# A change to a kernel

A Trainium2 kernel in raw Bass. Each change is traced through the code before it is run; then its result is given, and at the end why.

## The inputs

From the reference program:

~~~python
D_MODEL = 1024
BATCH = 1
SEQ = 256
DEPTH = 2
N_MIXERS = 2
PLE_DIM = 256
FFN_HIDDEN = ((8 * D_MODEL // 3 + 255) // 256) * 256
DA_HEADS = 8
DA_HEAD_DIM = D_MODEL // (2 * DA_HEADS)
Q_BLOCK = 128
NA_HEADS = 16
NA_HEAD_DIM = D_MODEL // NA_HEADS
GRID_W = 64
NA_KR = 8
NA_KC = 16
NORM_EPS = 1e-6
SUBLN_EPS = 1e-5
N_EVEN = (DEPTH + 1) // 2
N_ODD = DEPTH // 2
HEAD_DIM = 64
CONV_W = 3
A_W = D_MODEL // 2
B_W = D_MODEL - A_W
POOL_WINDOWS = (2, 4, 8, 16)
N_POOL = len(POOL_WINDOWS)
POOL_G = B_W // N_POOL
EV_IN_W = 3 * A_W + B_W
MIX_W = A_W + B_W
H_FOX = D_MODEL // (2 * HEAD_DIM)
H_MOBA = D_MODEL // (2 * HEAD_DIM)
H_ATT = H_FOX + H_MOBA
ATT_W = H_ATT * HEAD_DIM
OD_IN_W = 3 * ATT_W + H_FOX
ATTN_SCALE = HEAD_DIM ** -0.5
FOX_Q_BLOCK = 128
MOBA_BLOCK = 256
MOBA_TOPK = 3
MOBA_Q_CHUNK = 32
T5_BUCKETS = 32
T5_MAX_DIST = 128
FORGET_BIAS_INIT = 2.0
D_FF = 2816
RMS_EPS = 1e-6
_drawn_inputs = setup_inputs
def setup_inputs(seed=0):
    out = dict(first_inputs(seed))
    for name, value in second_inputs(seed + 1).items():
        if name != "x":
            out[name + "_2"] = value
    return out
def setup_inputs(seed=0):
    import zlib
    import numpy as np
    out = dict(_drawn_inputs(seed))
    spreads = {}
    factors = {'norm_ple': 5.121,
     'da_lambda_k1': 8.0,
     'da_lambda_q2': 8.0,
     'na_b_qkv': 3.552,
     'ffn_conv_b_2': 7.629}
    for name, (base, spread) in spreads.items():
        noise = np.random.default_rng([zlib.crc32(name.encode()), seed]).standard_normal(out[name].shape)
        drawn = base * np.exp(spread * noise) if base else spread * noise
        out[name] = jnp.asarray(drawn.astype(out[name].dtype))
    for name, factor in factors.items():
        out[name] = (out[name] * factor).astype(out[name].dtype)
    return out
~~~

## The kernel

This version passes the check below. Parts that the changes do not touch are left out, as marked.

~~~python
from contextlib import ExitStack
import numpy as np
import concourse.bass as bass
from concourse import mybir
F32 = mybir.dt.float32
F32R = mybir.dt.float32r
ALU = mybir.AluOpType
ACT = mybir.ActivationFunctionType
X = mybir.AxisListType.X
P = 128
D = 1024
S = 256
KT = D // P
TT = S // P
FFN = 2816
FT = FFN // P
HEADS = 16
PAIRS = HEADS // 2
# ... lines 19 to 22 left out
RING = 3
CHUNK = KT * 256
NORM_EPS = 1e-6
# ... lines 26 to 35 left out
    for layer in (0, 1):
# ... lines 37 to 49 left out
    return plan, start, tindex, at
PLAN, START, TINDEX, NCHUNKS = make_plan()
COUNT = {name: n for name, _, n in PLAN}
# ... lines 53 to 65 stand in the diff
        def sb(name, shape, dt=F32, c=ctx):
            return c.enter_context(nc.sbuf_tensor(name, shape, dt))
        def sem(name):
            return ctx.enter_context(nc.semaphore(name))
# ... lines 70 to 73 left out
        hn = sb("hn", [P, TT, D])
        xhi = sb("xhi", [P, KT, S], F32R)
        xlo = sb("xlo", [P, KT, S], F32R)
        gam = sb("gam", [P, 2, D])
        vbias = sb("vbias", [P, D])
        praw = sb("praw", [P, 2, S])
        phi = sb("phi", [P, 2, S], F32R)
        plo = sb("plo", [P, 2, S], F32R)
        col = sb("col", [P, NCOLS])
# ... lines 83 to 88 stand in the diff
        ostat = sb("ostat", [P, 3, PAIRS, TT])
        half = sb("half", [P, 16])
# ... lines 91 to 98 left out
        ctx.enter_context(nc.sbuf_tensor("bias_region", [P, HEADS * 6 * GRID_W], F32))
        with ExitStack() as c:
            hidhi = sb("hidhi", [P, FT, S], F32R, c)
            hidlo = sb("hidlo", [P, FT, S], F32R, c)
# ... lines 103 to 107 left out
            prob = sb("prob", [P, 4, TT * S], F32, c)
# ... lines 109 to 125 left out
        region = max(2 * FT * S + 6 * S, 16 * S + TT * D + 6 * TT * S + 16 * S)
        ctx.enter_context(nc.sbuf_tensor("mix_region", [P, region], F32))
        bank = [ctx.enter_context(nc.psum_tensor(f"bank{b}", [P, 512], F32)) for b in range(8)]
        w_in = [sem(f"w_in{i}") for i in range(RING)]
# ... lines 130 to 136 stand in the diff
        const_in = sem("const_in")
        gam_in = [sem(f"gam_in{i}") for i in range(2)]
# ... lines 139 to 152 left out
        ssq = sem("ssq")
        rstd_ok = sem("rstd_ok")
        hn_ok = sem("hn_ok")
        h_ok = sem("h_ok")
        tr_x = sem("tr_x")
        x_hi = sem("x_hi")
        x_lo = sem("x_lo")
# ... lines 160 to 199 left out
        ident = cst[:, C_ID:C_ID + P]
# ... lines 201 to 209 left out
        def tbank(t, n, proj=False):
            return bank[(0 if proj else 4) + 2 * t + n]
# ... lines 212 to 232 left out
        def _(sp):
            for t in range(TT):
                sp.dma_start(h[:, t, :], w["x"][t * P:(t + 1) * P, :]).then_inc(x_in, 16)
            for name, kind, n in PLAN:
                for i in range(n):
# ... lines 238 to 241 left out
                    if name[:3] == "ffn":
                        dst = [slot8(raw, c)[:, :, P * a:P * (a + 1)] for a in range(2)]
                    elif kind == "F":
                        dst = [slot8(raw, c)[:, 4 * a:4 * (a + 1), :] for a in range(2)]
                    else:
                        dst = [slot2(raw, c)[:, a:a + 1, :] for a in range(2)]
# ... lines 248 to 254 stand in the diff
        def _(gp):
            steps = [0]
            def link(ins):
                steps[0] += 1
                ins.then_inc(g_step, 1)
                gp.wait_ge(g_step, steps[0])
            gp.dma_start(cst[:], consts).then_inc(const_in, 16)
            gp.dma_start(col[:], cols).then_inc(const_in, 16)
            def load_gamma(n):
                gp.dma_start(gam[:, n % 2, :], w["gammas"][n].partition_broadcast(P)
                             ).then_inc(gam_in[n % 2], 16)
# ... lines 266 to 275 left out
            def load_neighbourhood():
# ... lines 277 to 280 left out
                gp.wait_ge(rpb_copied, 16)
                for r in range(2):
                    for m in range(6):
                        src = bass.AP(tensor=rpb_dram.tensor, offset=(m - 2 - r + 7) * width + 15,
# ... lines 285 to 303 stand in the diff
                    load_gamma(1)
                    gp.dma_start(lamv[:], w["lam"].partition_broadcast(P)).then_inc(lam_in, 16)
                    load_p(0)
                    gp.dma_start(vbias[:], w["v_bias"].partition_broadcast(P)
                                 ).then_inc(vbias_in, 16)
                    load_neighbourhood()
                    for j in range(PAIRS):
# ... lines 311 to 313 left out
                        nc.gpsimd.tensor_tensor(ostat[:, 2, j, :], ostat[:, 1, j, :],
                                                half[:, 0:2], ALU.pow).then_inc(o_rstd, 1)
                    gp.wait_ge(nab_in, 16 * 12)
                    view = nab[:].rearrange("p h (m c) -> p (h m) c", c=GRID_W)
                    mask = colmask.unsqueeze(1).to_broadcast([P, HEADS * 6, GRID_W])
                    nc.gpsimd.tensor_tensor(view, view, mask, ALU.add).then_inc(nab_ok, 1)
                rstd(NORM[f"ffn{layer}"])
                rstd(NORM[f"ple{layer}"])
# ... lines 322 to 329 stand in the diff
            gp.dma_start(pw[:], w["pool_w"].rearrange("g c d -> c g d")).then_inc(ev_in, 16)
            gp.dma_start(icnt[:], evconst).then_inc(ev_in, 16)
            link(nc.gpsimd.memset(pool[:, :, :, 0:16], 0.0))
            gp.wait_ge(copied, COPY_BASE["ev"] + 2)
            at = 0
            for level in range(4):
                n, to = 1 << level, 2 if at == 1 else 1
# ... lines 337 to 368 left out
        def _(ac):
            steps = [0]
            def link(ins):
                steps[0] += 1
                ins.then_inc(a_step, 1)
                ac.wait_ge(a_step, steps[0])
            def split(c):
                if c >= NCHUNKS:
                    return
                ac.wait_ge(w_in[c % RING], 32 * (c // RING + 1))
                if c >= RING:
                    ac.wait_ge(w_used, c - RING + 1)
                nc.scalar.copy(whi[:, c % RING, :], raw[:, c % RING, :]).then_inc(w_hi, 1)
            def split_p(layer):
                ac.wait_ge(p_in, 16 * (layer + 1))
# ... lines 384 to 408 stand in the diff
                ac.wait_ge(w_used, c + 1)
                if name == "qk1":
                    if i == 0:
                        ac.wait_ge(cst_ok, 1)
                    for f in range(2):
                        to = qk_tile(i) + f
                        ins = nc.scalar.activation(qkT[:, to, :], src[:, f * S:(f + 1) * S],
                                                   ACT.Identity, bias=pcol(COL_BQK + to),
                                                   scale=0.125 if i % 2 == 0 else 1.0)
# ... lines 418 to 430 left out
            def t_splits(name, skip=1):
                for i in range(COUNT[name] - skip):
                    split(START[name] + i + RING)
            def attention(a):
# ... lines 435 to 444 left out
                def take_T(u):
                    k = TR_BASE[a] + u
                    ac.wait_ge(prob_tr, k + 1)
                    if k >= 2:
                        ac.wait_ge(pv_out, k - 1)
                    n = 512 if a < 2 else 384
                    nc.scalar.copy(probT[:, k % 2, 0:n], bank[6][:, 0:n]).then_inc(probT_ok, 1)
# ... lines 452 to 457 left out
                def take_o(j):
                    if a == 0:
                        if j == 0:
                            ac.wait_ge(cst_ok, 1)
                        ac.wait_ge(o_tr, j + 1)
                        nc.scalar.activation(ohi[a][:, j, :], bank[6][:, 0:S], ACT.Copy,
                                             scale=pcol(COL_SUBLN)).then_inc(mix_hi, 1)
                    else:
                        ac.wait_ge(pv_out, TR_BASE[a] + 2 * j + 2)
                        nc.scalar.copy(ohi[a][:, j, :], bank[7][:, 0:S]).then_inc(mix_hi, 1)
                qk = ATTENTIONS[a][0]
                for s in range(STEPS):
                    u = s - 4
                    if a == 0:
                        if s % 2 == 0 and s >= 8:
# ... lines 473 to 485 stand in the diff
                        if s < 16:
                            copy_out(qk, s // 2)
                        if s < STEPS - 1:
                            split(START[qk] + s // 2 + RING)
            def ffn(layer):
# ... lines 491 to 496 left out
                for j in range(FT):
# ... lines 498 to 511 left out
                    else:
                        nc.scalar.activation(act[:, j % 3, :], b[:, 0:S], ACT.Silu
                                             ).then_inc(silu_ok, 1)
                        if j:
# ... lines 516 to 522 stand in the diff
            for layer in range(2):
# ... lines 524 to 547 stand in the diff
            ac.wait_ge(ya_ok, 1)
            nc.scalar.copy(xhi[:, 0:4, :], ya[:]).then_inc(mix_hi, 1)
            ac.wait_ge(pool_out, 4)
            for g in range(4):
# ... lines 552 to 562 stand in the diff
            link(nc.scalar.activation(osb_f(prob)[0], fb, ACT.Abs, bias=pcol(COL_BF)))
            link(nc.scalar.activation(osb_f(prob)[0], osb_f(prob)[0], ACT.Exp, scale=-1.0))
            nc.scalar.activation(osb_f(prob)[0], osb_f(prob)[0], ACT.Ln, bias=1.0
# ... lines 566 to 575 stand in the diff
            def link(ins):
                steps[0] += 1
                ins.then_inc(d_step, 1)
                ve.wait_ge(d_step, steps[0])
            def split(c):
                if c >= NCHUNKS:
                    return
                ve.wait_ge(w_hi, c + 1)
                nc.vector.tensor_tensor(wlo[:, c % RING, :], raw[:, c % RING, :],
                                        whi[:, c % RING, :].bitcast(F32), ALU.subtract
                                        ).then_inc(w_lo, 1)
            def split_p(layer):
# ... lines 588 to 615 stand in the diff
                sub = hi[:, 4 * i:4 * i + 4, t * P:(t + 1) * P].bitcast(F32)
                if scale is None:
# ... lines 618 to 642 stand in the diff
                            ins = nc.vector.tensor_tensor(to, tbank(t, n)[:],
                                                          vbias[:, n * 512:(n + 1) * 512], ALU.add)
# ... lines 645 to 647 left out
            def attention(a):
                base, units = SC_BASE[a], UNITS
# ... lines 650 to 683 left out
                def link_free(ins, k):
                    ins.then_inc(sc_free, 1)
                    ve.wait_ge(sc_free, k + 1)
                def normalise(u):
                    ve.wait_ge(exp_ok, base + u + 1)
# ... lines 689 to 702 stand in the diff
                    else:
                        for t in range(TT):
                            off, n = span(a, t)
# ... lines 706 to 717 left out
                def lo_out(j):
                    ve.wait_ge(mix_hi, MIX_BASE[ATTENTIONS[a][1]] + j + 1)
                    if a == 0:
                        ins = nc.vector.scalar_tensor_tensor(
                            out=olo[a][:, j, :], in0=bank[6][:, 0:S], scalar=pcol(COL_SUBLN),
                            in1=ohi[a][:, j, :].bitcast(F32), op0=ALU.mult, op1=ALU.subtract)
                    else:
                        ins = nc.vector.tensor_tensor(olo[a][:, j, :], bank[7][:, 0:S],
                                                      ohi[a][:, j, :].bitcast(F32), ALU.subtract)
                    ins.then_inc(mix_lo, 1)
                if a == 0:
                    ve.wait_ge(lam_exp, 1)
                    link(nc.vector.tensor_tensor(tiny[:, 61:62], tiny[:, 59:60], tiny[:, 58:59],
                                                 ALU.subtract))
                    link(nc.vector.tensor_scalar(tiny[:, 60:61], tiny[:, 61:62], -LAM_INIT, None,
# ... lines 733 to 748 stand in the diff
            def ffn(layer):
                name = f"ffn{layer}"
                conv = layer >= 2
                c0, base = START[name], FT * layer
                def lo(j):
                    ve.wait_ge(hid_hi, base + j + 1)
# ... lines 755 to 757 left out
                for j in range(FT):
# ... lines 759 to 771 left out
                    ve.wait_ge(silu_ok, base + j + 1)
                    if j >= 3:
                        ve.wait_ge(hid_lo, base + j - 2)
                    nc.vector.tensor_tensor(mul[:, j % 3, :], act[:, j % 3, :], b[:, S:2 * S],
                                            ALU.mult).then_inc(mul_ok, 1)
                    if j and not conv:
# ... lines 778 to 784 stand in the diff
                    out=onrm[:, 0, i * DH:(i + 1) * DH], in0=lamv[:, 2 * i, :],
                    in1=lamv[:, 2 * i + 1, :], scale=1.0, scalar=0.0, op0=ALU.mult, op1=ALU.add,
                    accum_out=tiny[:, 56 + i:57 + i])
                ins.then_inc(lam_sum, 1)
            split_p(0)
            for layer in range(2):
                qk, vn, wo = f"qk{layer}", f"v{layer}", f"wo{layer}"
                t_splits(vn)
# ... lines 793 to 817 stand in the diff
            link(nc.vector.tensor_tensor(cval[:], z[:, 4:8, :], z[:, 8:12, :], ALU.mult))
            for tap in range(3):
                for i in range(4):
# ... lines 821 to 824 left out
                    else:
                        ins = nc.vector.scalar_tensor_tensor(
# ... lines 827 to 836 left out
            ve.wait_ge(mix_hi, MIX_BASE["evout"] + 1)
            nc.vector.tensor_tensor(xlo[:, 0:4, :], ya[:], xhi[:, 0:4, :].bitcast(F32),
                                    ALU.subtract).then_inc(mix_lo, 1)
            ve.wait_ge(mix_hi, MIX_BASE["evout"] + 2)
            for g in range(4):
                ins = nc.vector.scalar_tensor_tensor(
# ... lines 843 to 855 stand in the diff
            lg, mn = osb_f(prob)
            link(nc.vector.tensor_scalar(mn, bank[cf % RING][:, 0:S], pcol(COL_BF), 0.0, ALU.add,
# ... lines 858 to 867 left out
                                  ).then_inc(f_ok, 1)
            t_splits("v3")
# ... lines 870 to 896 stand in the diff
                c = START[name] + i
                hi, lo = slot8(whi, c), slot8(wlo, c)
                pe.wait_ge(w_lo, c + 1)
                dst, cs = bank[c % RING][:, f * S:(f + 1) * S], slice(f * P, (f + 1) * P)
                for k in range(KT):
# ... lines 902 to 905 left out
                    ins = mm(dst, lo[:, k, cs], xhi[:, k, :], start=False, stop=(k == KT - 1))
                if last:
                    ins.then_inc(w_used, 1)
# ... lines 909 to 915 stand in the diff
                ts = slice(t * P, (t + 1) * P)
# ... lines 917 to 922 stand in the diff
                    for n in range(2):
                        mm(tbank(t, n, proj)[:], ah[:, k, ts], lo[:, kk, n * 512:(n + 1) * 512],
# ... lines 925 to 947 stand in the diff
                        pe.wait_ge(copied, COPY_BASE[name] + i - RING + 1)
                    f_chunk(name, i, norm_name if i == 0 else None)
            def ffn(layer, norm_name):
                for j in range(FT):
# ... lines 952 to 961 stand in the diff
                def scores(u):
                    j, m = u // 2, u % 2
                    rows = slice(DH * m, DH * (m + 1))
# ... lines 965 to 978 left out
                def transposes(u):
                    k = TR_BASE[a] + u
                    pe.wait_ge(prob_ok, k + 1)
                    if k >= 1:
                        pe.wait_ge(probT_ok, k)
                    if a == 0 and u >= 1:
                        pe.wait_ge(mix_lo, u)
                    src = prob[:, (2 * u if a == 0 else u) % 4, :]
                    for kt in range(TT):
                        for t in range(TT):
                            off, n = span(a, t)
                            if kt * P >= n:
                                continue
                            ins = nc.tensor.transpose(bank[6][:, tcol(a, kt, t):
                                                              tcol(a, kt, t) + P],
                                                      src[:, off + kt * P:off + (kt + 1) * P],
                                                      ident)
                    ins.then_inc(prob_tr, 1)
# ... lines 997 to 1027 left out
                for s in range(STEPS):
# ... lines 1029 to 1034 left out
                        scores(u)
                    if a == 0:
                        if s % 2 == 0 and s >= 8:
# ... lines 1038 to 1045 stand in the diff
                        f_tile(qk, s // 2, s % 2, s % 2 == 1)
                    else:
                        i = (s - 16) // 2
                        if s == 16:
                            pe.wait_ge(copied, COPY_BASE[qk] + 8)
                        pe.wait_ge(mix_lo, MIX_BASE[wo] + 2 * i + 2)
                        t_piece(wo, i, s % 2, ohi[a], olo[a], proj=True)
# ... lines 1053 to 1073 stand in the diff
            for g in range(4):
                pe.wait_ge(pool_ok, g + 1)
                if g == 0:
                    pe.wait_ge(ev_in, 32)
# ... lines 1078 to 1094 stand in the diff
    return (t * S, S) if a < 2 else ((0, P) if t == 0 else (P, S))
def tcol(a, kt, t):
    return kt * S + t * P if a < 2 or kt == 0 else S
# ... lines 1098 to 1110 left out
    diag = np.where(p[None, :] <= p[:, None], 0.0, MASKED)
# ... lines 1112 to 1170 left out
    for layer, (qkv, wo) in enumerate((("da_w_qkv", "da_w_o"), ("na_w_qkv", "na_w_o"))):
# ... lines 1172 to 1176 left out
    for layer in (2, 3):
# ... lines 1178 to 1186 left out
~~~

## The check

Each version is built for the chip and then run in the instruction-level simulator with its race detector on. The run must end, and the outputs must be finite and agree with the reference within bounds. A version can fail by a data race, a semaphore race, a deadlock, NaN or inf, wrong values, a read of memory that it has not written, or a refusal by the build. The simulator fills memory that was never written with NaN and refuses most reads of bytes that still belong to an earlier tile.

## Change 1, to the kernel above

~~~diff
--- before.py
+++ after.py
@@ -53,13 +53,18 @@
 NORMS = ("mix0", "ffn0", "ple0", "mix1", "ffn1", "ple1", "mid", "mix2", "ffn2", "mix3", "ffn3",
          "final")
 NORM = {name: n for n, name in enumerate(NORMS)}
+MID = NORM["mid"]
+def place(n, t):
+    return 2 * MID + 2 * t + n - MID if n in (MID, MID + 1) else 2 * n + t
 XNORM = {name: n for n, name in enumerate(m for m in NORMS if m != "mid")}
 UNITS = 2 * PAIRS
 SC_BASE = (0, UNITS, 2 * UNITS)
 TR_BASE = (0, PAIRS, PAIRS + UNITS)
+STEPS = 2 * (8 + 4)
+TAKE_O = {**{8 + 2 * j: j for j in range(PAIRS - 1)}, STEPS - 3: PAIRS - 1}
 MIX_BASE = {"wo0": 0, "wo1": 8, "evout": 16, "wo3": 18}
 ATTENTIONS = (("qk0", "wo0"), ("qk1", "wo1"), ("qk3", "wo3"))
-STEPS = 2 * (8 + 4)
+LEADING = ("gate0", "gate1", "evout", "down2")
 COPY_BASE = {"qk0": 0, "qk1": 8, "ev": 16, "qk3": 24}
 def mixer_kernel(nc, w, small, cols, consts, evconst, out):
     with ExitStack() as ctx:
@@ -83,6 +88,7 @@
         cst = sb("cst", [P, NCONST])
         lamv = sb("lamv", [P, 4, DH])
         tiny = sb("tiny", [P, 64])
+        diag = sb("diag", [P, TT, P])
         nmax = sb("nmax", [P, UNITS, TT])
         sums = sb("sums", [P, UNITS, TT])
         rsum = sb("rsum", [P, UNITS, TT])
@@ -130,7 +136,7 @@
         w_hi = sem("w_hi")
         w_lo = sem("w_lo")
         w_used = sem("w_used")
-        t0_out = sem("t0_out")
+        t_out = sem("t_out")
         x_in = sem("x_in")
         lam_in = sem("lam_in")
         vbias_in = sem("vbias_in")
@@ -248,7 +254,7 @@
                     for a in range(2):
                         sp.dma_start(dst[a], src[a]).then_inc(w_in[c % RING], 16)
             for t in range(TT):
-                sp.wait_ge(hn_ok, 4 * XNORM["final"] + 2 * t + 2)
+                sp.wait_ge(hn_ok, 2 * XNORM["final"] + t + 1)
                 sp.dma_start(out[t * P:(t + 1) * P, :], hn[:, t, :]).then_inc(store, 16)
             sp.wait_ge(store, 16 * TT)
         @block.gpsimd
@@ -285,19 +291,24 @@
                                       ap=[[size - 1, GRID_W], [rows * width, HEADS], [1, GRID_W]])
                         gp.dma_start(nab[GRID_W * r:GRID_W * (r + 1), :,
                                          GRID_W * m:GRID_W * (m + 1)], src).then_inc(nab_in, 16)
+            def rstd_tile(n, t):
+                gp.wait_ge(ssq, place(n, t) + 1)
+                link(nc.gpsimd.tensor_scalar(tiny[:, 4 + t:5 + t], tiny[:, 2 * t:2 * t + 1],
+                                             tiny[:, 2 * t + 1:2 * t + 2], NORM_EPS,
+                                             ALU.add, ALU.add))
+                nc.gpsimd.tensor_tensor(tiny[:, 6 + t:7 + t], tiny[:, 4 + t:5 + t],
+                                        half[:, 0:1], ALU.pow).then_inc(rstd_ok, 1)
+            def next_gamma(n):
+                if n + 2 < len(NORMS):
+                    if n == MID:
+                        gp.wait_ge(h_ok, 2 * place(n + 1, 1))
+                    else:
+                        gp.wait_ge(hn_ok, 2 * XNORM[NORMS[n]] + 2)
+                    load_gamma(n + 2)
             def rstd(n):
                 for t in range(TT):
-                    gp.wait_ge(ssq, 2 * n + t + 1)
-                    link(nc.gpsimd.tensor_scalar(tiny[:, 2 + t:3 + t], tiny[:, t:t + 1],
-                                                 1.0 / D, NORM_EPS, ALU.mult, ALU.add))
-                    nc.gpsimd.tensor_tensor(tiny[:, 4 + t:5 + t], tiny[:, 2 + t:3 + t],
-                                            half[:, 0:1], ALU.pow).then_inc(rstd_ok, 1)
-                if n + 2 < len(NORMS):
-                    if NORMS[n] == "mid":
-                        gp.wait_ge(h_ok, 4 * n + 4)
-                    else:
-                        gp.wait_ge(hn_ok, 4 * XNORM[NORMS[n]] + 4)
-                    load_gamma(n + 2)
+                    rstd_tile(n, t)
+                next_gamma(n)
             for layer in range(2):
                 rstd(NORM[f"mix{layer}"])
                 if layer == 0:
@@ -322,8 +333,11 @@
                 if layer == 0:
                     gp.wait_ge(w_used, START["proj0"] + 1)
                     load_p(1)
-            rstd(NORM["mid"])
-            rstd(NORM["mix2"])
+            for t in range(TT):
+                rstd_tile(MID, t)
+                rstd_tile(MID + 1, t)
+            next_gamma(MID)
+            next_gamma(MID + 1)
             gp.wait_ge(w_used, START["gate1"] + COUNT["gate1"])
             gp.dma_start(onehot[:], w["onehot"]).then_inc(t5_in, 16)
             gp.dma_start(relb[:], w["rel_bias"]).then_inc(t5_in, 16)
@@ -384,25 +398,47 @@
                 if layer:
                     ac.wait_ge(w_used, START["proj0"] + 1)
                 nc.scalar.copy(phi[:], praw[:]).then_inc(p_hi, 1)
-            def norm(name, late):
-                n = NORM[name]
-                for t in range(TT):
+            def squares(n, t):
+                name = NORMS[n]
+                for i in range(2):
                     if n == 0:
                         ac.wait_ge(x_in, 32)
                     else:
-                        ac.wait_ge(h_ok, 4 * (n - 1) + 2 * t + 2)
-                    nc.scalar.activation(hn[:, t, :], h[:, t, :], ACT.Square,
-                                         accum_out=tiny[:, t:t + 1]).then_inc(ssq, 1)
-                for c in late:
-                    split(c)
-                if name in ("mid", "final"):
-                    return
+                        ac.wait_ge(h_ok, 2 * place(n, t) - 4 + i + 1)
+                    ins = nc.scalar.activation(
+                        tbank(t, i, name in ("ffn0", "ffn1", "ffn3"))[:],
+                        h[:, t, i * 512:(i + 1) * 512], ACT.Square, scale=D ** -0.5,
+                        accum_out=tiny[:, 2 * t + i:2 * t + i + 1])
+                ins.then_inc(ssq, 1)
+            def take_x(name, t):
+                for i in range(2):
+                    ac.wait_ge(tr_x, 4 * XNORM[name] + 2 * t + i + 1)
+                    nc.scalar.copy(xhi[:, 4 * i:4 * i + 4, t * P:(t + 1) * P],
+                                   bank[4 + 2 * t + i][:].rearrange("p (k q) -> p k q", k=4)
+                                   ).then_inc(x_hi, 1)
+            def norm(name, produced=None, first=None, late=()):
+                leading = produced in LEADING
                 for t in range(TT):
-                    for i in range(2):
-                        ac.wait_ge(tr_x, 4 * XNORM[name] + 2 * t + i + 1)
-                        nc.scalar.copy(xhi[:, 4 * i:4 * i + 4, t * P:(t + 1) * P],
-                                       bank[4 + 2 * t + i][:].rearrange("p (k q) -> p k q", k=4)
-                                       ).then_inc(x_hi, 1)
+                    if first:
+                        first(t)
+                    if name == "mix2":
+                        squares(MID, t)
+                    squares(NORM[name], t)
+                    if t == 0 and leading:
+                        split(START[produced] + COUNT[produced] - 2 + RING)
+                    if leading or (t == 0 and name[:3] == "ple"):
+                        take_x(name, t)
+                    if t == 0 and name[:3] == "ple":
+                        for c in late:
+                            split(c)
+                if name[:3] == "ple":
+                    take_x(name, 1)
+                elif name != "final":
+                    if not leading:
+                        for t in range(TT):
+                            take_x(name, t)
+                    for c in late:
+                        split(c)
             def copy_out(name, i):
                 c = START[name] + i
                 src = bank[c % RING]
@@ -473,13 +509,12 @@
                             take_o((s - 8) // 2)
                         if s % 2 == 1 and 7 <= s < 23:
                             take_T((s - 7) // 2)
-                    else:
-                        if s % 2 == 1 and s >= 7 and (s - 7) // 2 < PAIRS:
-                            take_o((s - 7) // 2)
-                        if 1 <= u < units + 1:
-                            take_T(u - 1)
+                    elif 2 <= u < units + 2:
+                        take_T(u - 2)
                     if 0 <= u < units:
                         exps(u)
+                    if a > 0 and s in TAKE_O:
+                        take_o(TAKE_O[s])
                     if a == 0 and s % 2 == 1 and 7 <= s < 23:
                         square_o((s - 7) // 2)
                     if s % 2 == 1:
@@ -516,7 +551,7 @@
                             hi(j - 1)
                     split(c0 + j + RING)
                 hi(FT - 1)
-            norm("mix0", list(range(RING)))
+            norm("mix0", late=range(RING))
             ac.wait_ge(lam_sum, 2)
             nc.scalar.activation(tiny[:, 58:60], tiny[:, 56:58], ACT.Exp).then_inc(lam_exp, 1)
             split_p(0)
@@ -524,24 +559,24 @@
                 qk, vn, wo = f"qk{layer}", f"v{layer}", f"wo{layer}"
                 t_splits(vn, 0)
                 attention(layer)
-                norm(f"ffn{layer}", [START[wo] + 3 + RING])
+                norm(f"ffn{layer}", wo, late=[START[wo] + 3 + RING])
                 ffn(layer)
                 if layer == 1:
                     split_p(1)
                 t_splits(f"down{layer}")
                 last = START[f"down{layer}"] + COUNT[f"down{layer}"] - 1
-                norm(f"ple{layer}", [last + RING, last + 1 + RING])
-                t_splits(f"gate{layer}")
-                for t in range(TT):
-                    if t == 0:
-                        ac.wait_ge(t0_out, TINDEX[f"gate{layer}"] + 1)
-                    else:
-                        ac.wait_ge(w_used, START[f"gate{layer}"] + 4)
+                norm(f"ple{layer}", late=[last + RING, last + 1 + RING])
+                gate = f"gate{layer}"
+                t_splits(gate, 2)
+                def sigmoids(t):
                     for n in range(2):
+                        if 2 * t + n < 3:
+                            ac.wait_ge(t_out, 3 * TINDEX[gate] + 2 * t + n + 1)
+                        else:
+                            ac.wait_ge(w_used, START[gate] + COUNT[gate])
                         nc.scalar.activation(hn[:, t, n * 512:(n + 1) * 512], tbank(t, n)[:],
                                              ACT.Sigmoid).then_inc(g_out, 1)
-                norm("mix1" if layer == 0 else "mid", [START[f"gate{layer}"] + 3 + RING])
-            norm("mix2", [])
+                norm("mix1" if layer == 0 else "mix2", gate, sigmoids, [START[gate] + 3 + RING])
             for i in range(8):
                 copy_out("ev", i)
                 split(START["ev"] + i + RING)
@@ -552,11 +587,11 @@
                 ins = nc.scalar.activation(xhi[:, 4 + g, :], bank[4 + g][:, 0:S], ACT.Copy,
                                            scale=pcol(COL_PSCALE + g))
             ins.then_inc(mix_hi, 1)
-            t_splits("evout")
-            norm("ffn2", [START["evout"] + 3 + RING])
+            t_splits("evout", 2)
+            norm("ffn2", "evout", late=[START["evout"] + 3 + RING])
             ffn(2)
-            t_splits("down2")
-            norm("mix3", [START["down2"] + FT // 2 - 1 + RING])
+            t_splits("down2", 2)
+            norm("mix3", "down2", late=[START["down2"] + FT // 2 - 1 + RING])
             cf = START["f3"]
             split(cf + RING)
             fb = bank[cf % RING][:, 0:S]
@@ -566,10 +601,10 @@
                                  ).then_inc(f_log, 1)
             t_splits("v3", 0)
             attention(2)
-            norm("ffn3", [START["wo3"] + 3 + RING])
+            norm("ffn3", "wo3", late=[START["wo3"] + 3 + RING])
             ffn(3)
             t_splits("down3", 0)
-            norm("final", [])
+            norm("final")
         @block.vector
         def _(ve):
             steps = [0]
@@ -588,28 +623,63 @@
                 ve.wait_ge(p_hi, layer + 1)
                 nc.vector.tensor_tensor(plo[:], praw[:], phi[:].bitcast(F32), ALU.subtract
                                         ).then_inc(p_lo, 1)
-            def norm(name, late, early=()):
-                n = NORM[name]
+            def norm_tile(n, t):
+                ve.wait_ge(gam_in[n % 2], 16 * (n // 2 + 1))
+                direct = NORMS[n] in ("mid", "final")
+                if direct:
+                    ve.wait_ge(rstd_ok, place(n, t) + 1)
+                for i in range(2):
+                    half_row = slice(i * 512, (i + 1) * 512)
+                    g, hs = gam[:, n % 2, half_row], h[:, t, half_row]
+                    if direct:
+                        ins = nc.vector.scalar_tensor_tensor(
+                            out=(h if n == MID else hn)[:, t, half_row], in0=hs,
+                            scalar=tiny[:, 6 + t:7 + t], in1=g, op0=ALU.mult, op1=ALU.mult)
+                        if n == MID:
+                            ins.then_inc(h_ok, 1)
+                    else:
+                        if n:
+                            ve.wait_ge(h_ok, 2 * place(n, t) - 4 + i + 1)
+                        else:
+                            ve.wait_ge(x_in, 32)
+                        nc.vector.tensor_tensor(hn[:, t, half_row], hs, g, ALU.mult)
+                if n == MID:
+                    return
+                if not direct:
+                    ve.wait_ge(rstd_ok, place(n, t) + 1)
+                    ins = nc.vector.tensor_scalar(diag[:, t, :], ident, tiny[:, 6 + t:7 + t],
+                                                  None, ALU.mult)
+                ins.then_inc(hn_ok, 1)
+            def lo_x(name, t):
+                for i in range(2):
+                    ve.wait_ge(x_hi, 4 * XNORM[name] + 2 * t + i + 1)
+                    lo_of(xlo, xhi, t, i, None).then_inc(x_lo, 1)
+            def norm(name, produced=None, first=None, late=()):
+                leading = produced in LEADING
                 for t in range(TT):
-                    ve.wait_ge(gam_in[n % 2], 16 * (n // 2 + 1))
-                    ve.wait_ge(rstd_ok, 2 * n + t + 1)
-                    to = h if name == "mid" else hn
-                    for i in range(2):
-                        half_row = slice(i * 512, (i + 1) * 512)
-                        nc.vector.scalar_tensor_tensor(
-                            out=to[:, t, half_row], in0=h[:, t, half_row],
-                            scalar=tiny[:, 4 + t:5 + t], in1=gam[:, n % 2, half_row],
-                            op0=ALU.mult, op1=ALU.mult
-                        ).then_inc(h_ok if name == "mid" else hn_ok, 1)
-                for c in early:
-                    split(c)
-                if name not in ("mid", "final"):
-                    for t in range(TT):
-                        for i in range(2):
-                            ve.wait_ge(x_hi, 4 * XNORM[name] + 2 * t + i + 1)
-                            lo_of(xlo, xhi, t, i, None).then_inc(x_lo, 1)
-                for c in late:
-                    split(c)
+                    if first:
+                        first(t)
+                    if name == "mix2":
+                        norm_tile(MID, t)
+                    norm_tile(NORM[name], t)
+                    if leading or (t == 0 and name[:3] == "ple"):
+                        lo_x(name, t)
+                    if t == 0:
+                        if produced == "gate0":
+                            split(START[produced] + COUNT[produced] - 2 + RING)
+                        if name[:3] == "ple":
+                            for c in late:
+                                split(c)
+                if name[:3] == "ple":
+                    lo_x(name, 1)
+                elif name != "final":
+                    if not leading:
+                        for t in range(TT):
+                            lo_x(name, t)
+                    if produced and produced != "gate0":
+                        split(START[produced] + COUNT[produced] - 2 + RING)
+                    for c in late:
+                        split(c)
             def lo_of(lo, hi, t, i, scale):
                 src = bank[4 + 2 * t + i][:].rearrange("p (k q) -> p k q", k=4)
                 to = lo[:, 4 * i:4 * i + 4, t * P:(t + 1) * P]
@@ -618,25 +688,26 @@
                     return nc.vector.tensor_tensor(to, src, sub, ALU.subtract)
                 return nc.vector.scalar_tensor_tensor(out=to, in0=src, scalar=scale, in1=sub,
                                                       op0=ALU.mult, op1=ALU.subtract)
-            def t_ready(name, t):
-                if t == 0:
-                    ve.wait_ge(t0_out, TINDEX[name] + 1)
+            def t_ready(name, t, n):
+                if 2 * t + n < 3:
+                    ve.wait_ge(t_out, 3 * TINDEX[name] + 2 * t + n + 1)
                 else:
                     ve.wait_ge(w_used, START[name] + COUNT[name])
             def t_splits(name, skip=1):
                 for i in range(COUNT[name] - skip):
                     split(START[name] + i + RING)
             def update(name, proj=False):
-                for t in range(TT):
-                    t_ready(name, t)
+                def tile(t):
                     for n in range(2):
+                        t_ready(name, t, n)
                         hs = h[:, t, n * 512:(n + 1) * 512]
                         nc.vector.tensor_tensor(hs, tbank(t, n, proj)[:], hs, ALU.add
                                                 ).then_inc(h_ok, 1)
+                return tile
             def take_v(name):
                 for t in range(TT):
-                    t_ready(name, t)
                     for n in range(2):
+                        t_ready(name, t, n)
                         to = v[:, t, n * 512:(n + 1) * 512]
                         if name == "v1":
                             ve.wait_ge(vbias_in, 16)
@@ -689,14 +760,18 @@
                     link(nc.vector.reciprocal(rsum[:, u, :], sums[:, u, :]))
                     if a == 0:
                         if u % 2 == 0:
+                            for t in range(TT):
+                                off, n = span(a, t)
+                                p0 = prob[:, u % 4, off:off + n]
+                                ins = nc.vector.tensor_scalar(p0, p0, rsum[:, u, t:t + 1], None,
+                                                              ALU.mult)
+                            link(ins)
                             return
                         link(nc.vector.tensor_scalar(rsum[:, u, :], rsum[:, u, :], tiny[:, 60:61],
                                                      None, ALU.mult))
                         for t in range(TT):
                             off, n = span(a, t)
                             p0, p1 = (prob[:, (u - 1 + m) % 4, off:off + n] for m in range(2))
-                            link(nc.vector.tensor_scalar(p0, p0, rsum[:, u - 1, t:t + 1], None,
-                                                         ALU.mult))
                             ins = nc.vector.scalar_tensor_tensor(
                                 out=p0, in0=p1, scalar=rsum[:, u, t:t + 1], in1=p0,
                                 op0=ALU.mult, op1=ALU.add)
@@ -733,16 +808,16 @@
                                                  ALU.add))
                 for s in range(STEPS):
                     u = s - 4
-                    if a > 0 and s % 2 == 1 and s >= 7 and (s - 7) // 2 < PAIRS:
-                        lo_out((s - 7) // 2)
                     if 0 <= u < units:
                         bias_max(u)
+                    if a > 0 and s in TAKE_O:
+                        lo_out(TAKE_O[s])
                     if a == 0:
                         if s % 2 == 0 and s >= 8:
                             lo_out((s - 8) // 2)
                         if s % 2 == 1 and 7 <= s < 23:
                             norm_o((s - 7) // 2)
-                    if s % 2 == 0 and s >= 2:
+                    if s % 2 == 0 and 2 <= s < STEPS - 2:
                         split(START[ATTENTIONS[a][0]] + s // 2 - 1 + RING)
                     if 0 <= u < units:
                         normalise(u)
@@ -778,7 +853,7 @@
                         lo(j - 1)
                     split(c0 + j + RING)
                 lo(FT - 1)
-            norm("mix0", [1, 2], early=[0])
+            norm("mix0", late=range(RING))
             ve.wait_ge(lam_in, 16)
             for i in range(2):
                 ins = nc.vector.tensor_tensor_reduce(
@@ -793,25 +868,23 @@
                 take_v(vn)
                 split(START[vn] + 3 + RING)
                 attention(layer)
-                update(wo, proj=True)
-                norm(f"ffn{layer}", [START[wo] + 3 + RING])
+                norm(f"ffn{layer}", wo, update(wo, proj=True), [START[wo] + 3 + RING])
                 ffn(layer)
                 if layer == 1:
                     split_p(1)
-                t_splits(f"down{layer}")
-                update(f"down{layer}")
-                last = START[f"down{layer}"] + COUNT[f"down{layer}"] - 1
-                norm(f"ple{layer}", [last + RING, last + 1 + RING])
-                t_splits(f"gate{layer}")
-                for t in range(TT):
+                down, gate = f"down{layer}", f"gate{layer}"
+                t_splits(down)
+                last = START[down] + COUNT[down] - 1
+                norm(f"ple{layer}", None, update(down), [last + RING, last + 1 + RING])
+                t_splits(gate, 2)
+                def gated(t):
                     for n in range(2):
                         ve.wait_ge(g_out, 4 * layer + 2 * t + n + 1)
                         g = hn[:, t, n * 512:(n + 1) * 512]
                         link(nc.vector.tensor_tensor(g, tbank(t, n, True)[:], g, ALU.mult))
                         hs = h[:, t, n * 512:(n + 1) * 512]
                         nc.vector.tensor_tensor(hs, g, hs, ALU.add).then_inc(h_ok, 1)
-                norm("mix1" if layer == 0 else "mid", [START[f"gate{layer}"] + 3 + RING])
-            norm("mix2", [])
+                norm("mix1" if layer == 0 else "mix2", gate, gated, [START[gate] + 3 + RING])
             for i in range(6):
                 split(START["ev"] + i + RING)
             ve.wait_ge(copied, COPY_BASE["ev"] + 6)
@@ -843,13 +916,11 @@
                     out=xlo[:, 4 + g, :], in0=bank[4 + g][:, 0:S], scalar=pcol(COL_PSCALE + g),
                     in1=xhi[:, 4 + g, :].bitcast(F32), op0=ALU.mult, op1=ALU.subtract)
             ins.then_inc(mix_lo, 1)
-            t_splits("evout")
-            update("evout")
-            norm("ffn2", [START["evout"] + 3 + RING])
+            t_splits("evout", 2)
+            norm("ffn2", "evout", update("evout"), [START["evout"] + 3 + RING])
             ffn(2)
-            t_splits("down2")
-            update("down2")
-            norm("mix3", [START["down2"] + FT // 2 - 1 + RING])
+            t_splits("down2", 2)
+            norm("mix3", "down2", update("down2"), [START["down2"] + FT // 2 - 1 + RING])
             cf = START["f3"]
             split(cf + RING)
             ve.wait_ge(f_log, 1)
@@ -870,27 +941,21 @@
             take_v("v3")
             split(START["v3"] + 3 + RING)
             attention(2)
-            update("wo3", proj=True)
-            norm("ffn3", [START["wo3"] + 3 + RING])
+            norm("ffn3", "wo3", update("wo3", proj=True), [START["wo3"] + 3 + RING])
             ffn(3)
             t_splits("down3", 0)
-            update("down3")
-            norm("final", [])
+            norm("final", None, update("down3"))
         @block.tensor
         def _(pe):
             mm = nc.tensor.matmul
-            def norm(name):
-                n = XNORM[name]
-                for t in range(TT):
-                    if n == 0:
-                        pe.wait_ge(const_in, 32)
-                    for i in range(2):
-                        pe.wait_ge(hn_ok, 4 * n + 2 * t + i + 1)
-                        for k in range(4 * i, 4 * i + 4):
-                            ins = nc.tensor.transpose(
-                                bank[4 + 2 * t + i][:, (k % 4) * P:(k % 4 + 1) * P],
-                                hn[:, t, k * P:(k + 1) * P], ident)
-                        ins.then_inc(tr_x, 1)
+            def norm(name, t):
+                pe.wait_ge(hn_ok, 2 * XNORM[name] + t + 1)
+                for i in range(2):
+                    for k in range(4 * i, 4 * i + 4):
+                        ins = mm(bank[4 + 2 * t + i][:, (k % 4) * P:(k % 4 + 1) * P],
+                                 hn[:, t, k * P:(k + 1) * P], diag[:, t, :], start=True,
+                                 stop=True)
+                    ins.then_inc(tr_x, 1)
             def x_ready(name, t, i):
                 pe.wait_ge(x_lo, 4 * XNORM[name] + 2 * t + i + 1)
             def f_tile(name, i, f, last, norm_name=None):
@@ -909,7 +974,7 @@
             def f_chunk(name, i, norm_name=None):
                 for f in range(2):
                     f_tile(name, i, f, f == 1, norm_name if f == 0 else None)
-            def t_piece(name, i, t, ah, al, proj=False):
+            def t_piece(name, i, t, ah, al, proj=False, between=None):
                 c, n_chunks = START[name] + i, COUNT[name]
                 hi, lo = slot2(whi, c), slot2(wlo, c)
                 pe.wait_ge(w_lo, c + 1)
@@ -917,6 +982,17 @@
                 for kk in range(2):
                     k = 2 * i + kk
                     first, last = i == 0 and kk == 0, i == n_chunks - 1 and kk == 1
+                    if between and kk == 1:
+                        norm(between, 0)
+                    if last:
+                        for n in range(2):
+                            dst, cs = tbank(t, n, proj)[:], slice(n * 512, (n + 1) * 512)
+                            mm(dst, ah[:, k, ts], hi[:, kk, cs], start=first, stop=False)
+                            mm(dst, ah[:, k, ts], lo[:, kk, cs], start=False, stop=False)
+                            ins = mm(dst, al[:, k, ts], hi[:, kk, cs], start=False, stop=True)
+                            if 2 * t + n < 3:
+                                ins.then_inc(t_out, 1)
+                        continue
                     for n in range(2):
                         mm(tbank(t, n, proj)[:], ah[:, k, ts], hi[:, kk, n * 512:(n + 1) * 512],
                            start=first, stop=False)
@@ -925,23 +1001,26 @@
                            start=False, stop=False)
                     for n in range(2):
                         ins = mm(tbank(t, n, proj)[:], al[:, k, ts],
-                                 hi[:, kk, n * 512:(n + 1) * 512], start=False, stop=last)
+                                 hi[:, kk, n * 512:(n + 1) * 512], start=False, stop=False)
                 if t == TT - 1:
                     ins.then_inc(w_used, 1)
-                elif i == n_chunks - 1:
-                    ins.then_inc(t0_out, 1)
-            def t_op(name, ah, al, ready=None, proj=False):
-                for i in range(COUNT[name]):
-                    if ready:
-                        ready(i)
+            def t_op(name, ah, al, ready=None, proj=False, fresh=None, following=None):
+                count, lead = COUNT[name], name in LEADING
+                i = 0
+                while i < count:
+                    paired = fresh or (lead and i == count - 2)
+                    group = range(i, i + 2) if paired else range(i, i + 1)
                     for t in range(TT):
-                        t_piece(name, i, t, ah, al, proj)
-            def t_op_normed(name, norm_name):
-                for i in range(0, COUNT[name], 2):
-                    for t in range(TT):
-                        for k in range(2):
-                            x_ready(norm_name, t, 1)
-                            t_piece(name, i + k, t, xhi, xlo)
+                        if i == 0 and fresh and fresh != "mix0" and t == 1:
+                            norm(fresh, 1)
+                        for j in group:
+                            if fresh:
+                                x_ready(fresh, t, 1)
+                            if ready and t == 0:
+                                ready(j)
+                            halfway = lead and t == 1 and j == count - 1
+                            t_piece(name, j, t, ah, al, proj, following if halfway else None)
+                    i += len(group)
             def f_copied(name, norm_name):
                 for i in range(COUNT[name]):
                     if i >= RING:
@@ -952,10 +1031,10 @@
                     if j >= RING:
                         pe.wait_ge(mul_ok, FT * layer + j - RING + 1)
                     f_chunk(f"ffn{layer}", j, norm_name if j == 0 else None)
-            def down(layer):
+            def down(layer, following=None):
                 def ready(i):
                     pe.wait_ge(hid_lo, FT * layer + 2 * i + 2)
-                t_op(f"down{layer}", hidhi, hidlo, ready)
+                t_op(f"down{layer}", hidhi, hidlo, ready, following=following)
             def attention(a):
                 base, units = SC_BASE[a], UNITS
                 qk, wo = ATTENTIONS[a]
@@ -1038,8 +1117,8 @@
                             o_transposes((s - 8) // 2)
                         if s % 2 == 1 and 7 <= s < 23:
                             times_v((s - 7) // 2)
-                    elif 1 <= u < units + 1:
-                        transposes(u - 1)
+                    elif s == STEPS - 3:
+                        times_v(units - 1)
                     if s < 16:
                         if s % 2 == 0 and s // 2 >= RING:
                             pe.wait_ge(copied, COPY_BASE[qk] + s // 2 - RING + 1)
@@ -1053,21 +1132,30 @@
                     if a == 0:
                         if s % 2 == 0 and 6 <= s < 22:
                             transposes((s - 6) // 2)
-                    elif 1 <= u < units + 1:
-                        times_v(u - 1)
+                    else:
+                        if 2 <= u < units + 1:
+                            times_v(u - 2)
+                        if 1 <= u < units + 1:
+                            transposes(u - 1)
             for layer in range(2):
-                norm(f"mix{layer}")
-                t_op_normed(f"v{layer}", f"mix{layer}")
+                vn, mix, ple, gate = (f"{m}{layer}" for m in ("v", "mix", "ple", "gate"))
+                if layer == 0:
+                    for t in range(TT):
+                        norm(mix, t)
+                t_op(vn, xhi, xlo, fresh=mix)
                 attention(layer)
-                norm(f"ffn{layer}")
+                for t in range(TT):
+                    norm(f"ffn{layer}", t)
                 ffn(layer, f"ffn{layer}")
                 down(layer)
                 pe.wait_ge(p_lo, layer + 1)
                 pe.wait_ge(mul_ok, FT * (layer + 1))
-                t_op(f"proj{layer}", phi, plo, proj=True)
-                norm(f"ple{layer}")
-                t_op_normed(f"gate{layer}", f"ple{layer}")
-            norm("mix2")
+                for t in range(TT):
+                    t_piece(f"proj{layer}", 0, t, phi, plo, proj=True)
+                    if t == 0:
+                        norm(ple, 0)
+                t_op(gate, xhi, xlo, fresh=ple, following="mix1" if layer == 0 else "mix2")
+            norm("mix2", 1)
             f_copied("ev", "mix2")
             pe.wait_ge(t5_in, 32)
             mm(bank[3][0:8, 0:384], relb[:], onehot[:], start=True, stop=True).then_inc(t5_row, 1)
@@ -1078,17 +1166,18 @@
                 mm(bank[4 + g][:, 0:S], pw[:, g, :], pool[:, 1 if g % 2 == 0 else 2, g, 16:16 + S],
                    start=True, stop=True).then_inc(pool_out, 1)
             pe.wait_ge(mix_lo, MIX_BASE["evout"] + 2)
-            t_op("evout", xhi, xlo)
-            norm("ffn2")
+            t_op("evout", xhi, xlo, following="ffn2")
+            norm("ffn2", 1)
             ffn(2, "ffn2")
-            down(2)
-            norm("mix3")
+            down(2, "mix3")
+            norm("mix3", 1)
             x_ready("mix3", 1, 0)
             f_tile("f3", 0, 0, True, "mix3")
-            t_op_normed("v3", "mix3")
+            t_op("v3", xhi, xlo)
             pe.wait_ge(f_ok, 2)
             attention(2)
-            norm("ffn3")
+            for t in range(TT):
+                norm("ffn3", t)
             ffn(3, "ffn3")
             down(3)
 def span(a, t):
~~~

### Trace

1. The diff, hunk by hunk.
 - Constants: `place(n, t)`, `MID`, `TAKE_O`, `LEADING`; `STEPS` keeps its value, 24.
 - SBUF: `diag` [P, 2, 128] fp32, 1 KiB per partition. Semaphore `t0_out` becomes `t_out`.
 - SP: the final store waits on the new `hn_ok` count, one per tile.
 - GpSimd: `rstd_tile`, `next_gamma`; `mid` and `mix2` interleaved by tile; `tiny` columns 0-7.
 - ScalarE: `squares` writes its square to a PSUM bank, with accumulators in `tiny[2t+i]`; `take_x`; take_T/take_o timing; `sigmoids`.
 - VectorE: `norm_tile`, `lo_x`, per-half `t_ready`, `update` as a closure, an early scaling of `p0`, `gated`.
 - PE: norm becomes a matmul against `diag`, without its `const_in` wait; `t_piece` raises `t_out`; `t_op` groups chunks; attention is reordered.

2. Norm numbering. The order is mix0 0, ffn0 1, ple0 2, mix1 3, ffn1 4, ple1 5, mid 6, mix2 7, ffn2 8, mix3 9, ffn3 10, final 11. So place(6,0)=12, place(7,0)=13, place(6,1)=14, place(7,1)=15, place(8,0)=16. GpSimd runs MID/0, MID+1/0, MID/1, MID+1/1, which is the order 12 to 15, and each `rstd_ok` wait is `place + 1`. ScalarE issues `squares(MID, t)` then `squares(NORM["mix2"], t)`, the same order for `ssq`. These counts agree.

3. `h_ok` increments, all on VectorE. `update` gives 4 per call, `gated` gives 4 per layer, and `norm_tile(MID, t)` gives 2 per tile. The running total is wo0 4, down0 8, gate0 12, wo1 16, down1 20. The last norm of layer 1 adds gate1 tile 0 (22), mid tile 0 (24), gate1 tile 1 (26), mid tile 1 (28). The next increments come from `update("evout")`, 29 to 32.

4. `h_ok` readers on ScalarE: `2 * place(n, t) - 4 + i + 1`. For ffn0 tile 0 that is 1 and 2. For mid tile 0 it is 21 and 22, for mix2 tile 0 it is 23 and 24, for mix2 tile 1 it is 27 and 28, and for ffn2 tile 0 it is 29 and 30. All match step 3. Here `2 * place` carries an offset of 4, because mix0 has no update in front of it.

5. `h_ok` reader on GpSimd: `if n == MID: gp.wait_ge(h_ok, 2 * place(n + 1, 1))`. That is 2 × 15 = 30. The removed line was `gp.wait_ge(h_ok, 4 * n + 4)`, which is 28 at n = 6. Question: is 30 reached before something needs GpSimd's later work? By step 3 the total stops at 28 after mid, and 30 needs both halves of tile 0 of evout's update.

6. What sits behind that wait on GpSimd. `next_gamma(MID)` comes before `next_gamma(MID + 1)`, then `gp.wait_ge(w_used, ...gate1)`, the DMAs `onehot` and `relb` with `.then_inc(t5_in, 16)`, the `pw` and `icnt` DMAs with `ev_in`, and the pool memset and window sums. All are in program order on the issuing engine, so none is issued until h_ok reaches 30.

7. What evout needs. PE runs `f_copied("ev", "mix2")`, then `pe.wait_ge(t5_in, 32)`, then waits on `pool_ok` and `ev_in`, and only then `t_op("evout", ...)`. The sole printed source of `t5_in` is the pair of DMAs in step 6. VectorE's `update("evout")` waits on `t_out` for evout through `t_ready`, so increments 29 and 30 come after PE's evout matmuls. The cycle closes: GpSimd waits for h_ok 30, h_ok 30 waits for PE evout, and PE waits for t5_in from GpSimd. No printed line offers another increment of `h_ok`.

8. Can anything stop the run earlier? `next_gamma` for the other norms waits `hn_ok` at `2 * XNORM + 2`, two tiles per norm, and `norm_tile` raises it once per tile, so mix0 is 2 and ffn0 is 4: consistent. The `t_out` count per op is 3 (t=0 n=0, t=0 n=1, t=1 n=0) and the readers use `3 * TINDEX + 2t + n + 1`: consistent. The fourth half reads `w_used`, raised after the last matmul.

9. The dropped `const_in` wait. VectorE now reads `ident` to build `diag`, with only `rstd_ok`, `gam_in` and `x_in` waits printed ahead of it. GpSimd issues the constant DMA, and whether it waits for `const_in` before its first `rstd` lies in lines 266 to 275, which are left out. This stays a possible race, not a shown one.

10. New operands. The matmul takes `hn` and `diag`, both fp32 in SBUF, and writes 128 columns of one bank with `start=True`. Four such groups in one bank each finish in a single matmul, so the Trainium skill's PSUM rule about clearing has_written bits over a bank does no harm, since only bits are cleared and not data. ScalarE's fp32 square into PSUM is a 4-byte write, which is allowed.

11. Weighing. The possible race in step 9 rests on unseen lines. The wait of 30 against a total of 28 holds on every schedule and sits on GpSimd's only path to t5_in. The forecast is that the run halts after mix2, with GpSimd on `h_ok`, PE on `t5_in` and the other engines behind them.

Verdict before the run: it deadlocks (chance of passing: 4 in 100).

### Result

The version deadlocked.

~~~text
DeadlockException: Deadlock detected!
simulate(): machine quiescent with 23 timeline(s) still parked — deadlock:
  core 0 I-1881: parked on SemWait { wait: SyncWait { sync_type: semaphore, id: 160, ant_name: Some("pool_out"), wait_mode: sem_ge_imm, wait_value: Some(4), wait_reg: None }, receive_overhead_ns: 8 }
  core 0 I-3777: parked on SemWait { wait: SyncWait { sync_type: semaphore, id: 121, ant_name: Some("t5_row"), wait_mode: sem_ge_imm, wait_value: Some(1), wait_reg: None }, receive_overhead_ns: 7 }
[cut]
~~~

## Trying a fix

Steps 5 to 7 found it: `t5_row` at 1 and `pool_out` at 4 wait on PE, parked before them at `t5_in` 32; the message is cut. The wait needs mid's last increment, 28, so 30 must drop by 2.

~~~diff
--- before.py
+++ after.py
@@ -302,5 +302,5 @@
                 if n + 2 < len(NORMS):
                     if n == MID:
-                        gp.wait_ge(h_ok, 2 * place(n + 1, 1))
+                        gp.wait_ge(h_ok, 2 * place(n + 1, 1) - 2)
                     else:
                         gp.wait_ge(hn_ok, 2 * XNORM[NORMS[n]] + 2)
~~~

The wait becomes 28, reached when mid's tile 1 has read `gam[:, 0]`, so ffn2's gamma still overwrites it only afterwards. Increments 29 to 32 follow through `t5_in`, so they cannot race the wait. The later counts agree: ffn2 reads `h_ok` from 29, mix3 from 33, and the store waits for `hn_ok` 21 and 22. The risk is in code not yet run: evout, down2 and attention(2) in their new order, partly left out. Chance of passing: 83 in 100.

The patched version passed the check.

The run passes, which confirms 28 as the reachable count and shows that evout, down2 and `attention(2)` complete in their new order; the patched version was not run on a chip. The patch cures the fault. It gives up no part of the change: the wait still covers both tiles of mid. The printed ScalarE and VectorE readers of `h_ok` already carry their offset, so none of them needs mending.

## Why change 1 failed

The rule that decides it comes from the code: a wait must not need an increment that its own engine's later instructions enable. Before the change, `4 * n + 4` counted only increments up to mid's last, so ffn2's gamma load stayed behind mid's reads without needing evout.

The cycle is in the program's semaphores, so a chip would hang too (not run); the Trainium skill's hang-debugging page lists an unsatisfiable set of semaphore waits as a usual cause.

The trace in hindsight. The forecast before the run was right, and steps 5 to 7 decided it.

Step 9 rested on left-out lines. The printed part of the failing run's message reports no race there; the patched version has the same lines and passed, which settles it for the checker only. The counts in steps 2 to 4 and 8 hold on recounting.

To carry over. When a change renumbers a shared counter and rewrites its waits, total the increments that can occur while each wait is still pending and check that the awaited value does not depend on work queued behind that wait on the same engine. An offset used by one reader, here the `- 4` in ScalarE's and VectorE's waits, must be worked out separately for every other reader.
